# A change to a kernel

A Trainium2 kernel in raw Bass. Each change is traced through the code before it is run; then its result is given, and at the end why.

## The inputs

From the reference program:

~~~python
D_MODEL = 1024
BATCH = 1
SEQ = 512
DEPTH = 2
N_META = 16
H_A = 4
QK_NOPE = 128
QK_ROPE = 64
V_DIM = 128
Q_LORA = 256
KV_LORA = 128
ROPE_THETA = 10000.0
Q_BLOCK = 128
H_B = 8
N_B = 64
RW = H_B * N_B
DECAY_LORA = 64
AAA_LORA = 64
GATE_LORA = 128
VRES_LORA = 32
RWKV_GN_EPS = 64e-5
MIX = H_A * V_DIM + RW
MLA_COLS = Q_LORA + KV_LORA + QK_ROPE
RWKV_COLS = 3 * RW + 2 * DECAY_LORA + 2 * AAA_LORA + GATE_LORA
IN_COLS = MLA_COLS + RWKV_COLS
N_GROUPS = 4
EXPERTS_PER_GROUP = 8
N_EXPERTS = N_GROUPS * EXPERTS_PER_GROUP
TOP_K = 2
E_HID = 256
MOE_BLOCK = 128
DN_ALPHA = (2 * DEPTH) ** 0.25
DN_BETA = (8 * DEPTH) ** -0.25
LN_EPS = 1e-5
RMS_EPS = 1e-6
DEPTH_2 = 1
CTX_LEN = 256
GRID_W = 64
HEAD_DIM = 64
BRANCH_WIDTH = 512
N_BRANCH = 3
A_HEADS = 8
A_KV_HEADS = 2
WINDOW = 128
B_HEADS = 8
B_KV_HEADS = 2
C_HEADS = 4
C_DK = 128
C_DV = 128
CHUNK = 64
BLOCK = 128
D_FF = 2816
CONV_W = 3
AXIS_ROPE_DIM = HEAD_DIM // 2
N_MOD = 6
EPS = 1e-6
NEG_BIG = -1e30
def setup_inputs(seed=0):
    out = dict(first_inputs(seed))
    for name, value in second_inputs(seed + 1).items():
        if name != "x":
            out[name + "_2"] = value
    return out
def setup_inputs(seed=0):
    import zlib
    import numpy as np
    out = dict(_drawn_inputs(seed))
    spreads = {}
    factors = {'mla_q_norm': 7.266,
     'mla_kv_norm': 4.391,
     'mla_out_norm': 6.364,
     'rwkv_w2': 3.988,
     'rwkv_k_k': 8.0,
     'rwkv_k_a': 4.52,
     'rwkv_gn_g': 8.0,
     'rwkv_gn_b': 8.0,
     'rwkv_v0': 2.859,
     'moe_b_group': 8.0,
     'moe_b_expert': 8.0,
     'ctx_2': 4.554,
     'b_mod_2': 2.849,
     'norm_mix_2': 7.13,
     'norm_ffn_2': 9.616,
     'sink_a_2': 8.0,
     'qn_b_2': 8.0,
     'kn_b_2': 8.0,
     'gn_c_2': 8.0,
     'b_dw_2': 22.762}
    for name, (base, spread) in spreads.items():
        noise = np.random.default_rng([zlib.crc32(name.encode()), seed]).standard_normal(out[name].shape)
        drawn = base * np.exp(spread * noise) if base else spread * noise
        out[name] = jnp.asarray(drawn.astype(out[name].dtype))
    for name, factor in factors.items():
        out[name] = (out[name] * factor).astype(out[name].dtype)
    return out
~~~

## The kernel

This version passes the check below. Parts that the changes do not touch are left out, as marked.

~~~python
from contextlib import ExitStack
import numpy as np
import concourse.bass as bass
from concourse import mybir
P = 128
D = 1024
KD = D // P
SEQ, META = 512, 16
T = SEQ + META
TC = 88
NC1 = T // TC
HT = T // 2
LAYERS = 2
H_A, NOPE, ROPE, VD = 4, 128, 64, 128
Q_LORA, KV_LORA = 256, 128
H_B, N_B = 8, 64
RW = H_B * N_B
RT = RW // P
# ... lines 19 to 37 left out
WC = 48
WN = T // WC
WLEVELS = 6
# ... lines 41 to 56 left out
PARAMS1 = [("q_norm", 2), ("kv_norm", 1), ("out_norm", 4), ("mu_prev", UT), ("mu_next", UT),
           ("w0", 2 * RT), ("a0", 2 * RT), ("k_k", RT), ("k_a", RT), ("r_k", RT), ("gn_g", RT),
# ... lines 59 to 154 left out
def linear(k, name, strips, evac, on="vector", before=()):
    nc, ps = k.nc, k.ps
    tiles = [(s, key, outs) for s, (_, ts) in enumerate(strips) for key, outs in ts]
    upto = np.cumsum([len(ts) for _, ts in strips]).tolist()
    loads = [len(ld) for ld, _ in strips]
    with k.stage(f"{name}_w_even", f"{name}_w_odd", f"{name}_product", f"{name}_emptied",
# ... lines 161 to 188 left out
        def empty(eng):
            chain = Chain(eng, steps)
            for t, (s, key, outs) in enumerate(tiles):
                if t:
                    eng.wait_ge(emptied, t)
                eng.wait_ge(product, t + 1)
                evac(eng, chain, key, 2 * (t % 4)).then_inc(emptied, 1)
        if on == "vector":
            block.vector(empty)
        else:
            block.scalar(empty)
# ... lines 200 to 206 left out
def layer_norm(k, z, gain, bias, out, scratch, stat):
    nc, ps, cst = k.nc, k.ps, k.cst
    mean_w = k.ones_d
    with k.stage("ln_summed", "ln_centred", "ln_squared", "ln_root", "ln_scale", "ln_chain",
                 "ln_act") as (block, summed, centred, squared, root, scaled, steps, acts):
# ... lines 212 to 226 left out
        def _(dve):
# ... lines 228 to 232 left out
            dve.wait_ge(root, 1)
# ... lines 234 to 238 left out
        def _(act):
# ... lines 240 to 243 left out
            act.activation(split2(stat), ps[:, 2:4, 0:HT], ACT.Sqrt,
                           bias=k.eps("ln")).then_inc(root, 1)
# ... lines 246 to 255 left out
        last = pe.matmul(k.ps[32 * q:32 * q + 2, bank, 0:256], lhsT=k.c_silu[:, i, :],
                         rhs=tile[:, q * 256:(q + 1) * 256], start=(i == 0), stop=(i == KD - 1))
    return last
def turn_mods(k, pe, flat, bank, n=0):
# ... lines 260 to 265 left out
def turned_mods(k, v, bank, n=0):
# ... lines 267 to 269 left out
def mod_bias(k, g):
    b0 = COL2["b_mod"] + g * KD
    return k.par2[:, b0:b0 + KD].rearrange("p (q m) -> p q m", q=4)
# ... lines 273 to 276 left out
def prelude(k, a):
    nc, ps = k.nc, k.ps
# ... lines 279 to 286 left out
    with ExitStack() as tmp:
# ... lines 288 to 301 left out
        with k.stage("blanked", "consts_in", "par_in", "pos_in", "pos_set", "c_done", "ps_clear", "centred", "emb_squared", "emb_inverted", "late_clear",
# ... lines 303 to 333 left out
            def _(gp):
                gp.iota(pos[:, 0:META], pattern=[[1, META]], base=-META, channel_multiplier=0).then_inc(pos_set, 1)
                gp.memset(k.level[:, :, :, :], 0).then_inc(blanked, 1)
# ... lines 337 to 453 left out
def rms_scale(k, name, parts, width, ones, eps, scratch, stat):
    nc, ps = k.nc, k.ps
# ... lines 456 to 458 left out
    with k.stage(f"{name}_squared", f"{name}_summed", f"{name}_root", f"{name}_chain") as (
            block, squared, summed, root, steps):
        @block.vector
        def _(dve):
            for q, (n, i, t) in enumerate(flat):
                dve.tensor_tensor(scratch[:, q, 0:cols], t, t, ALU.mult).then_inc(squared, 1)
            for n in range(len(parts)):
                dve.wait_ge(root, n + 1)
                dve.reciprocal(stat[:, n, 0:cols], stat[:, n, 0:cols]).then_inc(steps, 1)
        @block.tensor
        def _(pe):
            q = 0
            for n, ts in enumerate(parts):
                pe.wait_ge(squared, q + len(ts))
                if n >= 4:
                    pe.wait_ge(root, n - 3)
# ... lines 475 to 482 left out
        def _(act):
            for n in range(len(parts)):
                act.wait_ge(summed, n + 1)
                act.activation(split2(stat[:, n, 0:cols]),
                               ps[:, 2 * (n % 4):2 * (n % 4) + 2, 0:half], ACT.Sqrt,
                               bias=k.eps(eps), scale=1.0 / width).then_inc(root, 1)
def rope(k, name, tiles, rot, cos, sin, tmp):
    nc, ps = k.nc, k.ps
# ... lines 491 to 513 left out
def mix_in(k, a, li):
    nc, ps = k.nc, k.ps
# ... lines 516 to 519 left out
    with ExitStack() as tmp:
# ... lines 521 to 549 left out
        with k.stage("par_in", "uq_in", "win_odd", "win_even", "rest_in", "grid_in", "lat_made", "lat_kept", "squared",
                     "summed", "root", "normed_in", "slot_made", "dve_emptied", "act_emptied", "filled", "emptied",
                     "padded", "scored", "peaked", "weighed", "normed", "turned", "kept", "valued", "stored", "keep_set",
                     "mix_chain", "act_chain") as (
                block, par_in, uq_in, win_odd, win_even, rest_in, grid_in, lat_made, lat_kept, squared, summed, root,
# ... lines 555 to 558 left out
            def _(sp):
# ... lines 560 to 579 left out
                for b in (0, N_B):
# ... lines 581 to 585 left out
                for s in range(1, UT // PER):
# ... lines 587 to 591 left out
                    if s == 2:
                        for half in (0, N_B):
                            at = slice(half, half + WC)
                            for n, src in enumerate(("k_low", "k_up", "k_low")):
                                sp.dma_start(k.level[at, :, n, :], a[src][0:WC, 0:WLEVELS, 0:WC]).then_inc(grid_in, 16)
# ... lines 597 to 603 left out
            def _(pe):
# ... lines 605 to 607 left out
                        for h in range(2):
                            for i in range(part * KD // 2, (part + 1) * KD // 2):
                                last = pe.matmul(ps[:, 2 * m + h, 0:HT], lhsT=k.mla_w[:, i, m * P:(m + 1) * P],
                                                 rhs=k.h[:, i, h * HT:(h + 1) * HT], start=(i == 0), stop=(i == KD - 1))
                        if part:
                            last.then_inc(lat_made, 1)
                def fill(x):
                    m, h = x // 2, x % 2
                    s, o = m // PER, m % PER * P
                    pe.wait_ge(win_in[s % 2], 16 * (s // 2 + 1))
                    if x:
                        pe.wait_ge(emptied, x)
                    else:
                        pe.wait_ge(lat_kept, 4)
                    for i in range(KD):
                        last = pe.matmul(ps[:, 7, 0:HT], lhsT=ring[(s + 1) % 2][:, i, o:o + P],
                                         rhs=k.h[:, i, h * HT:(h + 1) * HT], start=(i == 0), stop=(i == KD - 1))
                    last.then_inc(filled, 1)
                def sums(bank, tiles):
                    pe.wait_ge(squared, tiles[-1] + 1)
                    for h in range(2):
                        for n in tiles:
                            last = pe.matmul(ps[:, bank + h, 0:HT], lhsT=k.ones[:, :],
                                             rhs=sq[:, n, h * HT:(h + 1) * HT], start=(n == tiles[0]),
                                             stop=(n == tiles[-1]))
                    last.then_inc(summed, 1)
                fill(0)
                fill(1)
                sums(0, (0, 1))
                sums(2, (2,))
                fill(2)
                fill(3)
                pe.wait_ge(uq_in, 16 * 5)
                for t, (kind, m) in enumerate(slots):
                    if t == 0:
                        pe.wait_ge(normed_in, 2)
                    if kind == "k":
                        pe.wait_ge(normed_in, 3)
                    if kind == "r":
                        pe.wait_ge(dve_emptied, (1, 2, 6)[m])
                    if t >= 3:
                        eng, n = emptied_upto(t - 3)
                        pe.wait_ge(act_emptied if eng else dve_emptied, n)
                    o = two(t)
                    if kind == "v":
                        last = pe.matmul(ps[0:TC, 2 * (t % 3), 0:H_A * VD], lhsT=lat[:, 2, m * TC:(m + 1) * TC],
                                         rhs=wk[:, :, NOPE:NOPE + VD], start=True, stop=True)
                    else:
                        for h in range(2):
                            hs = slice(h * HT, (h + 1) * HT)
                            if kind == "q":
                                for i in range(2):
                                    last = pe.matmul(o[:, h, :], lhsT=w_uq[:, i, m * P:(m + 1) * P],
                                                     rhs=lat[:, i, hs], start=(i == 0), stop=(i == 1))
                            elif kind == "r":
                                last = pe.matmul(o[:, h, :], lhsT=k.rot1[:, :], rhs=turning[m][:, hs],
                                                 start=True, stop=True)
                            else:
                                last = pe.matmul(o[:, h, :], lhsT=wk[:, m, 0:NOPE], rhs=lat[:, 2, hs],
                                                 start=True, stop=True)
                    last.then_inc(slot_made, 1)
                fill(4)
                fill(5)
                pe.wait_ge(dve_emptied, sum(not x for x in by_act))
                pe.wait_ge(act_emptied, sum(by_act))
                def plain(i):
                    h, j = unit(i)
                    if i >= 2:
                        pe.wait_ge(weighed, i - 1)
                    for half in range(2):
                        pe.matmul(ps[0:TC, 2 * (i % 2) + half, 0:HT], lhsT=q[:, h, j * TC:(j + 1) * TC],
                                  rhs=kn[:, h, half * HT:(half + 1) * HT], start=True, stop=False)
# ... lines 680 to 724 left out
            def _(act):
# ... lines 726 to 728 left out
                for n, width in enumerate((Q_LORA, KV_LORA)):
                    act.wait_ge(summed, n + 1)
                    act.activation(split2(st[:, n, :]), ps[:, 2 * n:2 * n + 2, 0:HT], ACT.Sqrt, bias=k.eps("rms"),
                                   scale=1.0 / width).then_inc(root, 1)
# ... lines 733 to 754 left out
                                   ps[0:TC, 4:6, 0:HT].rearrange("p b (n q) -> p b n q", n=3),
                                   ACT.Copy).then_inc(kept, 1)
                for p in range(PAIRS):
                    weigh(2 * p)
                    if p:
                        keep(2 * p - 2)
                    weigh(2 * p + 1)
                    if p:
                        keep(2 * p - 1)
                keep(U - 2)
                keep(U - 1)
            @block.vector
            def _(dve):
                chain = Chain(dve, steps)
                dve.memset(pad[:, 0:1], 0.0).then_inc(padded, 1)
                dve.memset(pad[:, T + 1:T + 2], 0.0).then_inc(padded, 1)
                dve.wait_ge(padded, 2)
                dve.wait_ge(par_in, 16)
                c0, c1 = COL1["mu_prev"], COL1["mu_next"]
                chain(dve.tensor_tensor(k.keep[:, :], k.par1[:, c0:c0 + UT], k.par1[:, c1:c1 + UT], ALU.add))
                chain(dve.tensor_scalar(k.keep[:, :], k.keep[:, :], -1.0, 1.0, ALU.mult, ALU.add))
                for n in range(3):
                    dve.wait_ge(lat_kept, n + 1)
                    dve.tensor_tensor(sq[:, n, :], lat[:, n, :], lat[:, n, :], ALU.mult).then_inc(squared, 1)
                def empty(x):
                    m, h = x // 2, x % 2
                    dve.wait_ge(filled, x + 1)
                    dve.tensor_copy(pad[:, 1 + h * HT:1 + (h + 1) * HT], ps[:, 7, 0:HT]).then_inc(emptied, 1)
                    if h:
                        u = k.u[:, m, :]
                        dve.wait_ge(emptied, x + 1)
                        chain(dve.tensor_scalar(u, pad[:, 1:T + 1], k.keep[:, m:m + 1], None, ALU.mult))
                        chain(dve.scalar_tensor_tensor(u, pad[:, 0:T], k.p1("mu_prev", m), u, ALU.mult, ALU.add))
                        chain(dve.scalar_tensor_tensor(u, pad[:, 2:T + 2], k.p1("mu_next", m), u, ALU.mult, ALU.add))
                empty(0)
                for n in range(2):
                    dve.wait_ge(root, n + 1)
                    chain(dve.reciprocal(st[:, n, :], st[:, n, :]))
                    for i in ((0, 1), (2,))[n]:
                        gain = k.p1("q_norm", i) if i < 2 else k.p1("kv_norm")
                        dve.scalar_tensor_tensor(lat[:, i, :], lat[:, i, :], gain, st[:, n, :], ALU.mult,
                                                 ALU.mult).then_inc(normed_in, 1)
                    empty(n + 1)
                for t, (kind, m) in enumerate(slots):
                    if by_act[t]:
                        continue
                    dve.wait_ge(slot_made, t + 1)
                    if kind == "q":
                        dve.tensor_copy(split2(q[:, m, :]), two(t)).then_inc(dve_emptied, 1)
                    else:
                        x = turning[m]
                        chain(dve.tensor_tensor(split2(sq[:, m, :]), two(t), split2(k.sin[:, :]), ALU.mult))
                        chain(dve.tensor_tensor(x, x, k.cos[:, :], ALU.mult))
                        dve.tensor_tensor(x, x, sq[:, m, :], ALU.add).then_inc(dve_emptied, 1)
                    if t == 0:
                        empty(3)
                dve.wait_ge(dve_emptied, sum(not x for x in by_act))
                empty(4)
                empty(5)
                def peak(i):
                    m = small[:, i % 4, 0:1]
                    dve.wait_ge(scored, i + 1)
                    chain(dve.tensor_reduce(m, ps[0:TC, 2 * (i % 2):2 * (i % 2) + 2, 0:HT], AX.XY, ALU.max))
                    dve.tensor_scalar(m, m, -scale, None, ALU.mult).then_inc(peaked, 1)
                def norm(i):
                    s = small[:, i % 4, 1:2]
                    dve.wait_ge(weighed, i + 1)
                    chain(dve.reciprocal(s, s))
                    dve.tensor_scalar(pw[:, i % 4, :], pw[:, i % 4, :], s, None, ALU.mult).then_inc(normed, 1)
                def store(x):
                    h, half = piece(x)
                    dve.wait_ge(valued, x + 1)
                    dve.tensor_copy(k.att[:, h, half * HT:(half + 1) * HT], ps[:, 6, 0:HT]).then_inc(stored, 1)
                for p in range(PAIRS):
                    empty(EARLY + 2 * p)
                    peak(2 * p)
                    peak(2 * p + 1)
                    norm(2 * p)
                    norm(2 * p + 1)
                    empty(EARLY + 2 * p + 1)
# ... lines 835 to 838 left out
def rwkv_prep(k, a, li, key, v, decay_in, rate_in, gate_in, kk, sig, rate, y):
    nc, ps = k.nc, k.ps
    E, LOW = 64, 32
    with ExitStack() as tmp:
# ... lines 843 to 852 left out
        spread = sb("spread", [P, H_B, N_B])
        eps = sb("prep_eps", [P, 1])
        root = sb("prep_root", [P, T])
# ... lines 856 to 864 left out
        with k.stage("low_in", "v_out", "v_in", "tanh_made", "gate_made", "att_squared", "keyed", "summed", "rooted",
# ... lines 866 to 884 left out
            def _(gp):
# ... lines 886 to 890 left out
                for i in range(RT):
                    c = H_A + 2 * i
                    gp.tensor_copy(sel[:, H_A + i, :, c:c + 2],
                                   k.ones_h[:, None, 0:P:N_B].to_broadcast([P, 2, 2])).then_inc(sel_set, 1)
# ... lines 895 to 899 left out
                gp.tensor_copy(spread[:, :, :], few[:, H_A:H_A + H_B, None].to_broadcast([P, H_B, N_B])
# ... lines 901 to 903 left out
            def _(pe):
# ... lines 905 to 913 left out
                def operands(kind, d, m):
# ... lines 915 to 923 left out
                    if kind == "kk":
                        return spread[b, 2 * m:2 * m + 2, :].rearrange("p b n -> p (b n)"), root[b, :]
                    return few[b, m:m + 1].to_broadcast([H_A + H_B, P]), root[b, :]
# ... lines 927 to 959 left out
            def _(act):
                act.activation(decay_in, decay_in, ACT.Tanh).then_inc(tanh_made, 1)
                for t, (kind, d, m) in enumerate(slots):
                    if not by_act[t]:
                        continue
                    if t == MIX:
                        act.wait_ge(summed, 1)
                        act.wait_ge(eps_set, 2)
                        act.activation(split2(root[:, :]), ps[:, 6:8, 0:HT], ACT.Sqrt, bias=eps[:, 0:1]
# ... lines 969 to 974 left out
                    else:
                        dst, name = (rate, "a0") if kind == "rate" else (sig, "w0")
# ... lines 977 to 982 left out
            def _(dve):
# ... lines 984 to 1000 left out
                dve.reciprocal(root[:, :], root[:, :]).then_inc(inverted, 1)
# ... lines 1002 to 1017 left out
    nc, ps = k.nc, k.ps
# ... lines 1019 to 1032 left out
def wkv(k, a, r, key, v, kk, sig, rate, y):
    nc, ps = k.nc, k.ps
    R = WC + N_B
    LAST = WLEVELS - 1
    CHAINS, STEPS, GAP, RING = 2 * WN, 16, 4, 4
    with ExitStack() as tmp:
# ... lines 1039 to 1041 left out
        state = [sb(f"state{d}", [P, RT, N_B]) for d in range(2)]
# ... lines 1043 to 1046 left out
        side = [sb(f"side{d}", [P, RT, 2 * N_B]) for d in range(2)]
        rn = [sb(f"rn{d}", [R, RT, N_B]) for d in range(2)]
        uv = [sb(f"uv{z}", [R, 2, RT, N_B]) for z in range(RING)]
        e_end = [sb(f"e_end{z}", [P, RT, 1]) for z in range(RING)]
        kaprho = [sb(f"kaprho{z}", [P, RT, 2, WC]) for z in range(RING)]
        tok = [sb(f"tok{z}", [R, 2, RT, N_B]) for z in range(RING)]
        by = [[sb(f"by{b}{z}", [R, RT, 2, WC]) for z in range(RING)] for b in range(2)]
        inv = [sb(f"inv{z}", [P, 2, RT, WC]) for z in range(RING)]
        nt = [sb(f"nt{z}", [R, RT, WC]) for z in range(RING)]
# ... lines 1056 to 1065 left out
        ROWS_OF = [slice(0, N_B), slice(N_B, P)]
        OWN = [slice(0, WC), slice(N_B, R)]
        OTHER = [slice(N_B, R), slice(0, WC)]
        def heads():
            for f in range(RT):
                for b in range(2):
                    yield f, b, ROWS_OF[b], OWN[b]
# ... lines 1073 to 1076 left out
        with k.stage("y_cleared", "cleared", "side_blank", "v_turned", "v_kept", "uv_set", "keyed", "decays", "staged", "paired",
# ... lines 1078 to 1092 left out
            def _(gp):
# ... lines 1094 to 1103 left out
                for c, p in woven():
                    z, d = c % RING, c % 2
                    if p == 0:
# ... lines 1107 to 1111 left out
                        for b in range(2):
                            rows = ROWS_OF[b]
                            gp.tensor_tensor(side[d][rows, :, OWN[b]], cut(kk, c)[rows], cut(rate[d], c)[rows],
                                             ALU.mult).then_inc(keyed, 1)
                            gp.wait_ge(keyed, 4 * c + 2 * b + 1)
                            gp.tensor_tensor(side[d][rows, :, OTHER[b]], kh[d][rows, :, :], cut(key, c)[rows],
# ... lines 1118 to 1121 left out
                        gp.tensor_copy(inv[z][:, :, :, :].rearrange("p x f n -> p (x f) n"),
# ... lines 1123 to 1127 left out
                        for b in range(2):
                            gp.memset(uv[z][OWN[b], b, :, :], 0.0).then_inc(uv_set, 1)
                            gp.wait_ge(uv_set, 4 * c + 2 * b + 1)
                            gp.tensor_copy(uv[z][OTHER[b], b, :, :], v_tok[OTHER[b], chunk(c), :].rearrange(
# ... lines 1132 to 1134 left out
            def _(act):
# ... lines 1136 to 1139 left out
                for c, p in woven():
# ... lines 1141 to 1154 left out
                    elif p == 1:
                        for b, bank in enumerate((bank_b(c, 1), bank_a(c + 1))):
                            act.wait_ge(turned, 2 * c + b + 1)
                            act.activation(tok[z][:, b, :, :].rearrange("p f n -> p (f n)"),
                                           ps[0:R, bank, 0:RT * N_B], ACT.Copy).then_inc(tok_kept, 1)
                    elif 3 <= p < 13 and p % 2:
                        level = (p - 1) // 2
                        act.wait_ge(x_made[z], WLEVELS * n + level + 1)
                        act.activation(nt[z][:, :, :], ps[0:R, bank_a(c), 0:RT * WC].rearrange(
                            "p (f n) -> p f n", f=RT), ACT.Copy).then_inc(x_kept[z], 1)
                    elif p == 13:
                        act.wait_ge(right, c + 1)
                        act.activation(rn[d][:, :, :].rearrange("p f n -> p (f n)"),
                                       ps[0:R, bank_b(c, 0), 0:RT * N_B], ACT.Copy,
                                       scale=-1.0).then_inc(right_kept, 1)
                    elif p == 14:
                        act.wait_ge(solved, c + 1)
                        for b in range(2):
                            act.activation(uv[z][OWN[b], b, :, :].rearrange("p f n -> p (f n)"),
                                           ps[OWN[b], bank_b(c, 1), 0:RT * N_B], ACT.Copy).then_inc(u_kept, 1)
            @block.tensor
            def _(pe):
                for i in range(WN):
                    for f, b, hb, hw in heads():
                        last = pe.matmul(ps[OTHER[b], i // 2,
                                            (i % 2) * RW // 2 + f * N_B:(i % 2) * RW // 2 + (f + 1) * N_B],
                                         lhsT=v[hb, f, i * WC:(i + 1) * WC], rhs=k.ident[hb, hb],
# ... lines 1182 to 1186 left out
                for c, p in woven():
                    z, d, n = c % RING, c % 2, c // RING
                    i = chunk(c)
                    a0, b0, b1 = bank_a(c), bank_b(c, 0), bank_b(c, 1)
                    if p == 1:
                        if c >= RING:
                            pe.wait_ge(y_kept, c - RING + 1)
                            pe.wait_ge(state_kept, c - RING + 1)
                            pe.wait_ge(grafted[z], WLEVELS * n)
                        pe.wait_ge(staged, c + 1)
                        pe.wait_ge(paired, c + 1)
                        if c >= 1:
                            pe.wait_ge(tok_kept, 2 * c)
                        for f, b, hb, hw in heads():
                            last = pe.matmul(ps[0:R, (a0, b0)[b], f * 2 * WC:(f + 1) * 2 * WC],
                                             lhsT=side[d][hb, f, 0:R],
                                             rhs=kaprho[z][hb, f, :, :].rearrange("p x n -> p (x n)"),
                                             start=True, stop=True)
                            if f == RT - 1:
                                last.then_inc(crossed, 1)
                        if c >= 3:
                            pe.wait_ge(grafted[(c - 3) % RING], WLEVELS * ((c - 3) // RING + 1))
                        for f, b, hb, hw in heads():
                            last = pe.transpose(ps[0:R, (b1, bank_a(c + 1))[b], f * N_B:(f + 1) * N_B],
                                                side[d][hb, f, 0:R], k.ident[hb, hb])
                            if f == RT - 1:
                                last.then_inc(turned, 1)
                    elif p == 2:
                        pe.wait_ge(masked, 2 * c + 2)
                        for f, b, hb, hw in heads():
                            last = pe.matmul(ps[hw, a0, f * WC:(f + 1) * WC], lhsT=by[b][z][hw, f, 0, :],
                                             rhs=k.ident[hw, hw], start=True, stop=True)
                        last.then_inc(x_made[z], 1)
                    elif p < 13 and p % 2:
                        level = (p - 1) // 2
                        pe.wait_ge(grafted[z], WLEVELS * n + level)
                        for f, b, hb, hw in heads():
                            last = pe.matmul(ps[hw, a0, f * WC:(f + 1) * WC], lhsT=by[b][z][hw, f, 0, :],
                                             rhs=inv[z][hw, 0, f, :], start=True, stop=True)
                        last.then_inc(x_made[z], 1)
                    elif 3 < p < 13:
                        level = (p - 2) // 2
                        pe.wait_ge(x_kept[z], LAST * n + level)
                        if level < LAST:
                            for f, b, hb, hw in heads():
                                pe.matmul(ps[hw, a0, f * WC:(f + 1) * WC], lhsT=inv[z][hw, 1, f, :],
                                          rhs=nt[z][hw, f, :], start=True, stop=True)
                        for f, b, hb, hw in heads():
                            last = pe.matmul(ps[hw, a0, (RT + f) * WC:(RT + f + 1) * WC], lhsT=nt[z][hw, f, :],
                                             rhs=inv[z][hw, 1, f, :], start=True, stop=True)
                        last.then_inc(y_made[z], 1)
                    elif p == 13:
                        pe.wait_ge(masked, 2 * min(c + 3, CHAINS))
                        if c >= 2:
                            pe.wait_ge(state_kept, c - 1)
                            pe.wait_ge(y_kept, c - 1)
                        pe.wait_ge(uv_set, 4 * c + 4)
                        for f, b, hb, hw in heads():
                            pe.matmul(ps[hw, b0, f * N_B:(f + 1) * N_B], lhsT=kaprho[z][hb, f, 0, :],
                                      rhs=state[d][hb, f, :], start=(f == 0), stop=False)
                        for f, b, hb, hw in heads():
                            last = pe.matmul(ps[hw, b0, f * N_B:(f + 1) * N_B], lhsT=by[b][z][:, f, 0, :],
                                             rhs=uv[z][:, b, f, :], start=False, stop=(f == RT - 1))
                        last.then_inc(right, 1)
                    elif p == 14:
                        pe.wait_ge(tok_kept, 2 * min(c + 3, CHAINS))
                        pe.wait_ge(right_kept, c + 1)
                        pe.wait_ge(grafted[z], WLEVELS * (n + 1))
                        for f, b, hb, hw in heads():
                            last = pe.matmul(ps[hw, b1, f * N_B:(f + 1) * N_B], lhsT=inv[z][hw, 1, f, :],
                                             rhs=rn[d][hw, f, :], start=True, stop=True)
                        last.then_inc(solved, 1)
                    elif p == 15:
                        pe.wait_ge(u_kept, 2 * c + 2)
                        for f, b, hb, hw in heads():
                            pe.matmul(ps[hb, b1, f * WC:(f + 1) * WC], lhsT=state[d][hb, f, :],
                                      rhs=kaprho[z][hb, f, 1, :], start=(f == 0), stop=False)
                        for f, b, hb, hw in heads():
                            last = pe.matmul(ps[hb, b0, f * N_B:(f + 1) * N_B], lhsT=tok[z][:, b, f, :],
                                             rhs=uv[z][:, b, f, :], start=True, stop=True)
                        last.then_inc(grown, 1)
                        for f, b, hb, hw in heads():
                            last = pe.matmul(ps[hb, b1, f * WC:(f + 1) * WC], lhsT=uv[z][:, b, f, :],
                                             rhs=by[b][z][:, f, 1, :], start=False, stop=(f == RT - 1))
                        last.then_inc(out_made, 1)
            @block.vector
            def _(dve):
                chain = Chain(dve, steps)
                c0 = COL1["k_a"]
                dve.tensor_scalar(one_less[:, :], k.par1[:, c0:c0 + RT], -1.0, 1.0, ALU.mult,
                                  ALU.add).then_inc(cleared, 1)
                for d in range(2):
                    dve.memset(state[d][:, :, :], 0.0)
                    one = WC if d else 0
                    last = dve.memset(e_pos[d][:, :, one:one + 1], 1.0)
                last.then_inc(cleared, 1)
                dve.wait_ge(cleared, 2)
                for c, p in woven():
                    z, d, n = c % RING, c % 2, c // RING
                    a0, b0, b1 = bank_a(c), bank_b(c, 0), bank_b(c, 1)
                    if p == 0:
                        dve.wait_ge(decays, 3 * c + 3)
                        if c >= RING:
                            dve.wait_ge(out_made, c - RING + 1)
                        dve.wait_ge(keyed, 4 * c + 4)
                        wide = side[d][:, :, :].rearrange("p f (x n) -> p f x n", x=2)[:, :, :, 0:WC]
                        dve.tensor_tensor(wide, wide, e_neg[d][:, :, None, :].to_broadcast([P, RT, 2, WC]),
                                          ALU.mult).then_inc(staged, 1)
                        dve.tensor_tensor(kaprho[z][:, :, 0, :], cut(kk, c), e_pos[d][:, :, d:d + WC], ALU.mult)
                        dve.tensor_tensor(kaprho[z][:, :, 1, :], cut(r, c), e_pos[d][:, :, 1 - d:1 - d + WC],
                                          ALU.mult).then_inc(paired, 1)
                    elif p == 1:
                        for b, bank in enumerate((a0, b0)):
                            dve.wait_ge(crossed, 2 * c + b + 1)
                            dve.tensor_tensor(
                                by[b][z][:, :, :, :].rearrange("p f x n -> p f (x n)"),
                                ps[0:R, bank, 0:RT * 2 * WC].rearrange("p (f n) -> p f n", f=RT),
                                k.tri2[0:R, 2 * d + b, :, :].rearrange("p x n -> p (x n)")[:, None, :].to_broadcast(
                                    [R, RT, 2 * WC]), ALU.mult).then_inc(masked, 1)
                    elif p == 2:
                        dve.wait_ge(inv_set, c + 1)
                        dve.wait_ge(masked, 2 * c + 2)
                        for b in range(2):
                            dve.copy_predicated(
                                inv[z][OWN[b], 1, :, :],
                                k.level[OWN[b], 0, d + 1, None, :].to_broadcast([WC, RT, WC]),
                                by[b][z][OWN[b], :, 0, :])
                        dve.wait_ge(x_made[z], WLEVELS * n + 1)
                        dve.copy_predicated(
                            inv[z][0:R, 0, :, :], k.level[0:R, 0, d, None, :].to_broadcast([R, RT, WC]),
                            ps[0:R, a0, 0:RT * WC].rearrange("p (f n) -> p f n", f=RT)).then_inc(grafted[z], 1)
                    elif 3 < p < 13 and p % 2 == 0:
                        level = (p - 2) // 2
                        dve.wait_ge(y_made[z], LAST * n + level)
                        if level < LAST:
                            dve.copy_predicated(
                                inv[z][0:R, :, :, :],
                                k.level[0:R, level, d:d + 2, None, :].to_broadcast([R, 2, RT, WC]),
                                ps[0:R, a0, 0:2 * RT * WC].rearrange("p (x f n) -> p x f n", x=2, f=RT)
                            ).then_inc(grafted[z], 1)
                        else:
                            dve.copy_predicated(
                                inv[z][0:R, 1, :, :], k.level[0:R, level, d + 1, None, :].to_broadcast([R, RT, WC]),
                                ps[0:R, a0, RT * WC:2 * RT * WC].rearrange("p (f n) -> p f n", f=RT)
                            ).then_inc(grafted[z], 1)
                    elif p == 15:
                        dve.wait_ge(grown, c + 1)
                        dve.wait_ge(out_made, c + 1)
                        chain(dve.tensor_tensor(state[d][:, :, :], state[d][:, :, :],
                                                ps[:, b0, 0:RT * N_B].rearrange("p (f n) -> p f n", f=RT),
                                                ALU.add))
                        dve.tensor_tensor(state[d][:, :, :], state[d][:, :, :],
                                          e_end[z][:, :, :].to_broadcast([P, RT, N_B]),
                                          ALU.mult).then_inc(state_kept, 1)
                        if c >= 1:
                            dve.wait_ge(y_kept, c)
                        dve.tensor_tensor(cut(y, c), cut(y, c),
                                          ps[:, b1, 0:RT * WC].rearrange("p (f n) -> p f n", f=RT),
                                          ALU.add).then_inc(y_kept, 1)
def mix_close(k, a, li, r, key, v, rate, sig, kk, y, gate_in):
    nc, ps = k.nc, k.ps
    bonus, sq, s = sig[0], sig[1], kk
    with ExitStack() as tmp:
# ... lines 1350 to 1354 left out
        root = sb("gn_root", [H_B, T])
# ... lines 1356 to 1369 left out
        with k.stage("att_w0", "att_w1", "y_w", "sel_set", "spread_set", "pool_chain", "slot_made", "emptied", "gn_squared",
# ... lines 1371 to 1383 left out
            def _(gp):
                gp.memset(sel[:, :, :], 0.0).then_inc(pool_steps, 1)
                gp.wait_ge(pool_steps, 1)
                for i in range(RT):
                    gp.tensor_copy(sel[:, i, 2 * i:2 * i + 2], k.ones_h[:, 0:P:N_B]).then_inc(sel_set, 1)
                for i in range(RT):
                    gp.tensor_copy(spread[:, i, :].rearrange("p (b n) -> p b n", b=2),
                                   k.ident[0:H_B, 2 * i:2 * i + 2, None].to_broadcast([H_B, 2, N_B])
                                   ).then_inc(spread_set, 1)
            @block.tensor
            def _(pe):
# ... lines 1395 to 1408 left out
                for t, (kind, n) in enumerate(slots):
# ... lines 1410 to 1425 left out
                    for h in range(2):
# ... lines 1427 to 1432 left out
                        elif kind == "scale":
                            last = pe.matmul(o, lhsT=spread[:, n, :], rhs=root[:, hs], start=True, stop=True)
# ... lines 1435 to 1451 left out
                for f in range(KD):
                    pe.wait_ge(act_steps, f + 1)
                    for h in range(2):
                        last = pe.matmul(ps[N_B * h:N_B * h + NR, 2, 0:HT], lhsT=k.router[:, f, :],
# ... lines 1456 to 1458 left out
            def _(act):
# ... lines 1460 to 1463 left out
                act.activation(split2(root[:, :]), ps[0:H_B, 6:8, 0:HT], ACT.Sqrt, bias=k.eps("gn")[0:H_B],
                               scale=1.0 / N_B).then_inc(gn_rooted, 1)
# ... lines 1466 to 1475 left out
            def _(dve):
                chain = Chain(dve, steps)
                def empty(kind, n):
                    t = at(kind, n)
                    dve.wait_ge(slot_made, t + 1)
                    if t:
                        dve.wait_ge(emptied, t)
                    o = two(t)
                    if kind == "mean":
                        last = dve.scalar_tensor_tensor(split2(y[:, n, :]), o, -1.0 / N_B, split2(y[:, n, :]),
                                                        ALU.mult, ALU.add)
                    elif kind == "bonus":
                        last = dve.tensor_tensor(split2(bonus[:, n, :]), o, split2(v[:, n, :]), ALU.mult)
                    elif kind == "scale":
                        chain(dve.scalar_tensor_tensor(split2(y[:, n, :]), split2(y[:, n, :]), k.p1("gn_g", n), o,
                                                       ALU.mult, ALU.mult))
                        last = dve.scalar_tensor_tensor(y[:, n, :], y[:, n, :], k.p1("gn_b", n), bonus[:, n, :],
                                                        ALU.add, ALU.add)
                    elif kind == "gate":
                        last = dve.tensor_tensor(split2(y[:, n, :]), o, split2(y[:, n, :]), ALU.mult)
                    elif kind == "att":
                        last = dve.scalar_tensor_tensor(split2(k.h[:, n, :]), split2(k.h[:, n, :]), ALPHA, o,
                                                        ALU.mult, ALU.add)
                    else:
                        last = dve.tensor_tensor(split2(k.h[:, n, :]), split2(k.h[:, n, :]), o, ALU.add)
                    last.then_inc(emptied, 1)
# ... lines 1502 to 1508 left out
                for i in range(RT):
                    empty("mean", i)
                bonus_input(0)
                bonus_input(1)
                empty("att", 0)
                bonus_input(2)
                empty("att", 1)
                bonus_input(3)
                for i in range(RT):
                    empty("bonus", i)
                dve.wait_ge(gn_rooted, 1)
                dve.reciprocal(root[:, :], root[:, :]).then_inc(gn_inverted, 1)
                for kind, n in slots[at("att", 2):]:
                    empty(kind, n)
# ... lines 1523 to 1532 left out
                for b in (0, N_B):
# ... lines 1534 to 1549 left out
        of = slice(i, i + KD // 2)
# ... lines 1551 to 1555 left out
    nc, ps = k.nc, k.ps
# ... lines 1557 to 1572 left out
def route(k, a, li, rt, gate, dest, slots, owner, turns_left):
    nc, ps = k.nc, k.ps
# ... lines 1575 to 1583 left out
    one = sb("one", [TC, 8, NC1, 1])
    ohg = sb("oh_group", [TC, NC1, GROUPS])
    oh = [sb(f"oh{n}", [TC, NC1, PER_GROUP]) for n in range(2)]
    both = [sb(f"assigned{n}", [TC, NC1, EXPERTS]) for n in range(2)]
# ... lines 1588 to 1606 left out
    with k.stage("logits_made", "h_turned", "h_kept", "h_stored", "g_shifted", "g_exp", "e_shifted", "e_exp",
# ... lines 1608 to 1627 left out
        def _(pe):
            for j in range(NC1):
                of = slice(N_B * (2 * j // NC1), N_B * (2 * j // NC1) + NR)
# ... lines 1631 to 1766 left out
    nc, ps = k.nc, k.ps
# ... lines 1768 to 1991 left out
def combine(k, a, li, cb, gate, dest):
    nc, ps = k.nc, k.ps
# ... lines 1994 to 2000 left out
    with k.stage(*landed_names, "first_weighted", "weighted", "summed", "meant", "squared", "rooted", "inverted",
# ... lines 2002 to 2063 left out
        def _(act):
# ... lines 2065 to 2073 left out
            def root(j):
# ... lines 2075 to 2086 left out
            for j in range(NC1):
                square(j)
                root(j)
# ... lines 2090 to 2137 left out
    nc, ps = k.nc, k.ps
# ... lines 2139 to 2169 left out
def scale_inputs(k, a, t, x, mod, gain, hl, hc, w_in, ring, ring_in):
    nc, ps = k.nc, k.ps
# ... lines 2172 to 2178 left out
    with k.stage(*[f"late_in{i}" for i in range(KD)], "streamed", "strip_kept", "strip_turned", "ctx_landed", "squared", "squared_ctx", "summed", "summed_ctx", "root", "root_ctx",
# ... lines 2180 to 2182 left out
        (streamed, strip_kept, strip_turned, ctx_landed, squared, squared_ctx, summed, summed_ctx, root, root_ctx,
# ... lines 2184 to 2227 left out
        def _(act):
# ... lines 2229 to 2231 left out
            for j in range(CT):
# ... lines 2233 to 2237 left out
                if j == 0:
                    act.wait_ge(summed, 1)
                    act.activation(st[:, :], ps[:, 0, 0:SEQ], ACT.Sqrt, bias=k.eps("rms"),
                                   scale=1.0 / D).then_inc(root, 1)
# ... lines 2242 to 2251 left out
        def _(dve):
# ... lines 2253 to 2256 left out
            dve.wait_ge(root, 1)
# ... lines 2258 to 2276 left out
    nc, ps = k.nc, k.ps
# ... lines 2278 to 2283 left out
    tiles = ([("q", 1, m, 1) for m in range(4)] + [("k", n, 0, c) for n in (1, 0) for c in range(2)]
             + [("q", 0, m, 1) for m in range(4)] + [("v", 0, j, 1) for j in range(ST)])
# ... lines 2286 to 2423 left out
def branch_attention(k, a, at, w_in, hl, hc, q, kt, v, ys, cq, lf, cv, gate_w, gate_w_in):
    nc, ps = k.nc, k.ps
# ... lines 2426 to 2472 left out
    with k.stage("tables_in", "wc_even", "wc_odd", "scored", "peaked", "weighed", "sunk", "normed", "turned",
# ... lines 2474 to 2602 left out
        def _(dve):
# ... lines 2604 to 2640 left out
            def empty(t):
                _, kind, c, m = fills[t]
                dve.wait_ge(filled, t + 1)
                if kind == "q":
                    dst, src = cq[:, 2 * c + m, :], ps[:, 7, :]
                else:
                    dst, src = dest[kind][:, m, 256 * c:256 * (c + 1)], ps[:, 7, 0:256]
                dve.tensor_copy(dst, src).then_inc(emptied, 1)
# ... lines 2649 to 2668 left out
            for i in range(N):
# ... lines 2670 to 2674 left out
                if first % 2:
                    empty(first // 2)
                if i + 1 < N:
                    norm(i + 1)
                for x in range(first + 1, halves_by[i]):
                    if x % 2:
                        empty(x // 2)
            store(BLOCKS - 1)
def gated_scan(k, a, t, w_in, hl, q, lf, v, yc, cg, gate_w, gate_w_in, first_w, close_in):
    nc, ps = k.nc, k.ps
# ... lines 2685 to 2689 left out
    after = [sb(f"after{d}", [P, P]) for d in D2]
    level = [sb(f"level{d}", [P, 8, P]) for d in D2]
# ... lines 2692 to 2727 left out
    with k.stage("spans_in", "bound_in", "wcg_in0", "wcg_in1", "gate_made", "gate_kept", "q_ready", "prepared",
# ... lines 2729 to 2739 left out
        def _(sp):
# ... lines 2741 to 2743 left out
            for d in D2:
                sp.dma_start(after[d][:, :], a["k_after"][d]).then_inc(spans_in, 16)
                sp.dma_start(spans[d][:, :, :], a["k_spans"][d]).then_inc(spans_in, 16)
                sp.dma_start(level[d][:, :, :], a["k_level"][d]).then_inc(spans_in, 16)
# ... lines 2748 to 2906 left out
                act.activation(soft_of(r, d), soft_of(r, d), ACT.Ln, bias=k.eps("one")).then_inc(soft_log, 1)
                act.wait_ge(lifted, 2 * r + d + 1)
                act.activation(lift_of(r, d), lift_of(r, d), ACT.Ln, bias=k.eps("one")).then_inc(lift_log, 1)
# ... lines 2910 to 2966 left out
        def _(dve):
# ... lines 2968 to 2975 left out
            def weigh(r, d, by):
                dve.wait_ge(ahead_exp, 2 * r + d + 1)
                dve.wait_ge(kc_made, 2 * r + d + 1)
                dve.tensor_tensor(k_of(r, d), k_of(r, d), by, ALU.mult).then_inc(weighed, 1)
# ... lines 2980 to 3017 left out
            for i in range(N + 2):
# ... lines 3019 to 3030 left out
                if 1 <= i <= N:
# ... lines 3032 to 3035 left out
                    dve.tensor_tensor(g[(i - 1) % 2][:, :, :].rearrange("p (b l) n -> p b (l n)", b=2), ps[:, 4:6, :],
                                      level[d][:, :, :].rearrange("p (b l) n -> p b (l n)", b=2),
# ... lines 3038 to 3084 left out
def close(k, a, tl, w_in, hl, hc, ys, mod, gain, x, first_w, close_in):
    nc, ps = k.nc, k.ps
    RING, STRIP, H = 5, 256, SEQ // 2
# ... lines 3088 to 3093 left out
    sums = [sb(f"w_sums{z}", [P, 3, 4 * P]) for z in range(2)]
# ... lines 3095 to 3103 left out
    sq, root, sq_end, rows = up, up[:, 4:8, :], hl, acc
# ... lines 3105 to 3114 left out
    loads, item, users, strips, at = [], {}, [], [], {}
# ... lines 3116 to 3120 left out
        at[kind, n, s] = len(strips)
# ... lines 3122 to 3177 left out
    with k.stage("p6_made", "p7_made", "p3_made", "made", "p1_kept", "split", "t_made", "u2_made", "u34_made",
# ... lines 3179 to 3327 left out
        def _(act):
# ... lines 3329 to 3352 left out
            for j, (kind, n, s, *_) in enumerate(strips):
# ... lines 3354 to 3365 left out
                if j == 0:
                    for h in range(4):
                        act.wait_ge(c_summed, h + 1)
                        act.activation(root[:, h, :], ps[:, 4 + h, :], ACT.Sqrt, bias=k.eps("rms"),
# ... lines 3370 to 3409 left out
        def _(dve):
# ... lines 3411 to 3456 left out
            def finish(j):
# ... lines 3458 to 3462 left out
                if kind == "up":
                    a0, a1 = acc[:, 2 * s, :], acc[:, 2 * s + 1, :]
                    dve.wait_ge(gate_kept, j // 2 + 1)
                    if n == 0:
                        dve.tensor_tensor(a0, a0, g0, ALU.mult)
# ... lines 3468 to 3473 left out
                    dve.tensor_tensor(a0, a0, t0, ALU.add)
# ... lines 3475 to 3516 left out
            def scale_c(h):
                dve.wait_ge(c_root, h + 1)
                chain(dve.reciprocal(root[:, h, :], root[:, h, :]))
                chain(dve.scalar_tensor_tensor(yc[:, h, :], yc[:, h, :], k.p2("gn_c"), root[:, h, :],
# ... lines 3521 to 3580 left out
        k.ps = k.top.enter_context(nc.psum_tensor("ps", [P, 8, 512], F32))
# ... lines 3582 to 3605 left out
def first_block(k, a):
    nc = k.nc
    with ExitStack() as s1:
# ... lines 3609 to 3611 left out
        k.level = k.sb("level", [P, WLEVELS, 3, WC], I32, stack=s1)
# ... lines 3613 to 3616 left out
        k.router_b = k.sb("router_b", [N_B + NR, 1], stack=s1)
        k.logits_t = k.sb("logits_t", [N_B + NR, HT], stack=s1)
        k.before = k.sb("before", [TC, TC], stack=s1)
# ... lines 3620 to 3643 left out
def _shape_constants():
# ... lines 3645 to 3647 left out
    inv = np.float32(10000.0) ** (-np.arange(0, ROPE, 2, dtype=np.float32) / np.float32(ROPE))
    cst[:, 6] = np.tile(inv.astype(np.float32), 4)
# ... lines 3650 to 3653 left out
    half = np.arange(P) // N_B
# ... lines 3655 to 3672 left out
        same = t[:, None] // (2 * s) == t[None, :] // (2 * s)
# ... lines 3674 to 3699 left out
    spans, level = np.zeros((P, 8, P), np.float32), np.zeros((P, 8, P), np.float32)
    for l in range(LEVELS2):
# ... lines 3702 to 3704 left out
        level[:, l] = (s // (2 * w) == m // (2 * w)) & (s // w % 2 == 0) & (m // w % 2 == 1)
    spans[:, 7] = s <= m
    level[:, 7] = s == m
    c["k_spans"] = np.stack([spans, spans[::-1, :, ::-1]])
    c["k_level"] = np.stack([level, level[::-1, :, ::-1]])
    after = (s > m).astype(np.float32)
# ... lines 3711 to 3715 left out
def kernel(**inputs):
# ... lines 3717 to 3721 left out
    names1 = {"q_norm": "mla_q_norm", "kv_norm": "mla_kv_norm", "out_norm": "mla_out_norm",
              "mu_prev": "rwkv_mu_prev", "mu_next": "rwkv_mu_next", "w0": "rwkv_w0", "a0": "rwkv_a0",
# ... lines 3724 to 3728 left out
    two = lambda v: np.concatenate([v, v], axis=-1)
# ... lines 3730 to 3751 left out
~~~

## The check

Each version is built for the chip and then run in the instruction-level simulator with its race detector on. The run must end, and the outputs must be finite and agree with the reference within bounds. A version can fail by a data race, a semaphore race, a deadlock, NaN or inf, wrong values, a read of memory that it has not written, or a refusal by the build. The simulator fills memory that was never written with NaN and refuses most reads of bytes that still belong to an earlier tile.

## Change 1, to the kernel above

~~~diff
--- before.py
+++ after.py
@@ -1221,19 +1221,19 @@
                         level = (p - 1) // 2
                         pe.wait_ge(grafted[z], WLEVELS * n + level)
                         for f, b, hb, hw in heads():
-                            last = pe.matmul(ps[hw, a0, f * WC:(f + 1) * WC], lhsT=by[b][z][hw, f, 0, :],
+                            last = pe.matmul(ps[OTHER[b], a0, f * WC:(f + 1) * WC], lhsT=by[b][z][hw, f, 0, :],
                                              rhs=inv[z][hw, 0, f, :], start=True, stop=True)
                         last.then_inc(x_made[z], 1)
                     elif 3 < p < 13:
                         level = (p - 2) // 2
                         pe.wait_ge(x_kept[z], LAST * n + level)
-                        if level < LAST:
-                            for f, b, hb, hw in heads():
-                                pe.matmul(ps[hw, a0, f * WC:(f + 1) * WC], lhsT=inv[z][hw, 1, f, :],
-                                          rhs=nt[z][hw, f, :], start=True, stop=True)
                         for f, b, hb, hw in heads():
-                            last = pe.matmul(ps[hw, a0, (RT + f) * WC:(RT + f + 1) * WC], lhsT=nt[z][hw, f, :],
-                                             rhs=inv[z][hw, 1, f, :], start=True, stop=True)
+                            far = OTHER[b]
+                            if level < LAST:
+                                pe.matmul(ps[hw, a0, f * WC:(f + 1) * WC], lhsT=inv[z][far, 1, f, :],
+                                          rhs=nt[z][far, f, :], start=True, stop=True)
+                            last = pe.matmul(ps[far, a0, (RT + f) * WC:(RT + f + 1) * WC], lhsT=nt[z][far, f, :],
+                                             rhs=inv[z][far, 1, f, :], start=True, stop=True)
                         last.then_inc(y_made[z], 1)
                     elif p == 13:
                         pe.wait_ge(masked, 2 * min(c + 3, CHAINS))
@@ -1242,10 +1242,10 @@
                             pe.wait_ge(y_kept, c - 1)
                         pe.wait_ge(uv_set, 4 * c + 4)
                         for f, b, hb, hw in heads():
-                            pe.matmul(ps[hw, b0, f * N_B:(f + 1) * N_B], lhsT=kaprho[z][hb, f, 0, :],
+                            pe.matmul(ps[OTHER[b], b0, f * N_B:(f + 1) * N_B], lhsT=kaprho[z][hb, f, 0, :],
                                       rhs=state[d][hb, f, :], start=(f == 0), stop=False)
                         for f, b, hb, hw in heads():
-                            last = pe.matmul(ps[hw, b0, f * N_B:(f + 1) * N_B], lhsT=by[b][z][:, f, 0, :],
+                            last = pe.matmul(ps[OTHER[b], b0, f * N_B:(f + 1) * N_B], lhsT=by[b][z][:, f, 0, :],
                                              rhs=uv[z][:, b, f, :], start=False, stop=(f == RT - 1))
                         last.then_inc(right, 1)
                     elif p == 14:
@@ -1253,8 +1253,9 @@
                         pe.wait_ge(right_kept, c + 1)
                         pe.wait_ge(grafted[z], WLEVELS * (n + 1))
                         for f, b, hb, hw in heads():
-                            last = pe.matmul(ps[hw, b1, f * N_B:(f + 1) * N_B], lhsT=inv[z][hw, 1, f, :],
-                                             rhs=rn[d][hw, f, :], start=True, stop=True)
+                            far = OTHER[b]
+                            last = pe.matmul(ps[hw, b1, f * N_B:(f + 1) * N_B], lhsT=inv[z][far, 1, f, :],
+                                             rhs=rn[d][far, f, :], start=True, stop=True)
                         last.then_inc(solved, 1)
                     elif p == 15:
                         pe.wait_ge(u_kept, 2 * c + 2)
@@ -1308,7 +1309,7 @@
                         dve.wait_ge(masked, 2 * c + 2)
                         for b in range(2):
                             dve.copy_predicated(
-                                inv[z][OWN[b], 1, :, :],
+                                inv[z][OTHER[b], 1, :, :],
                                 k.level[OWN[b], 0, d + 1, None, :].to_broadcast([WC, RT, WC]),
                                 by[b][z][OWN[b], :, 0, :])
                         dve.wait_ge(x_made[z], WLEVELS * n + 1)
~~~

### Trace

1. The diff, all inside `wkv`, with `OWN = [0:48, 64:112]`, `OTHER = [64:112, 0:48]`, `R = 112`, `hw = OWN[b]`.
- Hunk 1a (PE, odd p from 3 to 11): the output in bank `a0` moves to `OTHER[b]`. The operands stay at `hw`.
- Hunk 1b (PE, even p from 4 to 12): two loops merge and read `inv[z][far, 1]` and `nt[z][far]`. The first product goes to `hw`, the second to `far`.
- Hunk 2 (PE, p = 13): both groups in bank `b0` write `OTHER[b]`.
- Hunk 3 (PE, p = 14): reads `inv[z][far, 1]` and `rn[d][far]`, output in `b1` stays at `hw`.
- Hunk 4 (DVE, p = 2): the `copy_predicated` output becomes `inv[z][OTHER[b], 1]`. Mask and data stay at `OWN[b]`.
No wait, increment or allocation changes.

2. Does each head's data stay consistent? Take b = 0, own rows 0:48, far rows 64:112.
- p = 2: DVE puts `by[0][z][0:48, :, 0, :]` into `inv[z][64:112, 1]`. PE still writes `ps[hw, a0]`, copied to `inv[z][0:R, 0]` row for row, so slot 0 of head 0 is in 0:48.
- p = 3, level 1: `by[0][0:48]` times `inv[0:48, 0]` lands in `ps[64:112, a0]`. ACT copies `ps[0:R, bank_a(c), 0:RT * WC]` to `nt[z]`, so head 0's `nt` is in 64:112.
- p = 4, level 1: `inv[64:112, 1]` with `nt[64:112]` gives columns 0:192 on 0:48 and columns 192:384 on 64:112. The DVE graft sends x = 0 to slot 0 on 0:48 and x = 1 to slot 1 on 64:112.
- p = 7 and 8, level 3: the same pattern. p = 12, level 5 = `LAST`: only the second product, grafted into `inv[z][0:R, 1]`.
- For b = 1 the halves mirror.
Slot 0 lives on `OWN`, slot 1 and `nt` live on `OTHER`, at every level.

3. Do the masks and the start value depend on the half? `k.level[at, :, n, :]` is loaded `for half in (0, N_B)` from the same `a[src][0:WC, 0:WLEVELS, 0:WC]`, so rows 0:48 equal rows 64:112. Rows 48:64 hold the zeros of `gp.memset(k.level...)`, so gap rows are never grafted. The source of `gp.tensor_copy(inv[z][:, :, :, :]...)` is left out; its destination covers all 128 partitions and both slots, behind `inv_set`. The masks are symmetric across the halves.

4. Hunks 2 and 3. Head 0's right side lands in `ps[64:112, b0]`, ACT copies `ps[0:R, bank_b(c, 0)]` into `rn[d]`, and p = 14 reads `rn[d][64:112]` with `inv[z][64:112, 1]`. The result returns to `ps[0:48, b1]`, which `uv[z][OWN[b], b]` reads. The Trainium skill, PSUM — Partial Sum Buffer, says a first matmul clears the written-bits over the bank on the quadrants it writes. Order at p = 13: (f0, b0) starts quadrants 2-3, (f0, b1) starts quadrants 0-1, and f = 1..3 overwrite cleared columns. The second loop accumulates. The two groups stay in disjoint quadrants.

5. Unwritten reads. The set of partitions written per bank is {0:48, 64:112} at each changed step, before and after the change. The rows of `nt`, `rn` and `inv` read at `far` are covered by full `0:R` copies. No new byte is read ahead of its writer.

6. Semaphores. For c = 0: `x_made[0]` reaches 1 at p = 2, then 2..6, which is `WLEVELS`. `y_made[0]` counts 1..5 = `LAST`. For c = 4 (z = 0, n = 1) the waits are `6 + level + 1` and `5 + level`. The increment stays on the last matmul of each loop, and the Trainium skill, TensorE: Matmul & The Clock Gate, says matmuls start and end in program order. At p = 3 PE waits on `grafted[z] >= 6n + 1`, the last DVE instruction of p = 2, as before. p = 4 reads `inv[far, 1]` behind `x_kept`, which follows that chain. The counts are untouched.

7. Row tiles sharing a bank. The PSUM rules say two row tiles of one tiling mode writing one bank × quadrant together collide, and matmul order alone does not separate them. In hunk 1b, bank `a0`, level below `LAST`:
- (f0, b0): row tile 64 writes quadrants 0-1, columns 0:48, then quadrants 2-3, columns 192:240.
- (f0, b1): row tile 0 writes quadrants 2-3, columns 0:48, then quadrants 0-1, columns 192:240.
- (f1, b0): row tile 64 writes quadrants 0-1 again.
Adjacent matmuls from row tiles 64 and 0 therefore hit the same bank × quadrant with no wait between them. In the old loops, row tile 0 wrote only quadrants 0-1 and row tile 64 only 2-3. This hazard is new, and it arises on every chain at p = 4, 6, 8 and 10. In hunks 1a and 3 each row tile keeps one quadrant pair. In hunk 2 the second loop uses all rows, as before.

8. Matmul legality. The tile row comes from the operands' start, the column from the output's start. Both operands share a start (0 or 64), and outputs start at 0 or 64. Positions (0, 64) and (64, 0) meet that rule.

9. Hunk 4 legality. The Trainium skill, VectorE: DVE Perf Modes, says the back end refuses `CopyPredicated` when the start partitions of its SBUF inputs differ. Mask `k.level[OWN[b]]` and data `by[b][z][OWN[b]]` both start at 0, then both at 64. Only the output starts in the other half, a 48-partition write shifted by 64. A predicated copy keeps the old output bytes by not writing them, so the output is not listed among the inputs. Whether a 48-partition output may start elsewhere, the Trainium skill does not say. This point stays open as a possible refusal, with no printed line forcing it.

10. Weighing. The values trace through consistently (steps 2 to 4), and reads and semaphores hold (steps 5 and 6). The shifted output in hunk 4 would be met first, at build, but it is only possible. The interleaving in step 7 follows from printed lines: `ps[far, a0, (RT + f) * WC:...]` from row tile 64 is followed directly by `ps[hw, a0, f * WC:...]` from row tile 0 on partitions 64:112, with nothing ordering them. It is present on every schedule from c = 0, p = 4. The forecast is a PSUM bank conflict, provided the race detector follows row tiles; if it does not, the version passes.

Verdict before the run: it fails with a data race (chance of passing: 42 in 100).

### Result

The version failed with a data race.

~~~text
PsumBankConflict: PSUM bank conflict (core 0): PE WRITE(ps) and the earlier PE WRITE(ps) both use PSUM bank 0, partitions 64-95, and nothing orders them: the earlier instruction is PE instruction #1023 and engine PE is only synchronized with PE instructions through #1021. PSUM collision: two Tensor Engine matmuls from different row tiles (stationary operands at SBUF partitions 64 and 0, tiling mode 64x64) write the same PSUM bank quadrant (partitions 64-111 and 64-111) without ordering. The PE array runs different row tiles of one tiling mode concurrently; on trn2 this is NRT error 1004 (PSUM_COLLISION) at 4 or more fp32 columns per matmul and silently wrong sums at 1-2 columns.
Prior Instruction I-3752 :  PE Matmult out=[dt.float32@ps_set+262336:[[4096, 48], [1, 48]]] in=[dt.float32@inv0_set+24768:[[384, 48], [1, 48]], dt.float32@nt0_set+12288:[[192, 48], [1, 48]]] start_tensor_calc=True stop_tensor_calc=True tile_size=(64, 64) tile_position=(64, 64) 
Current Instruction I-3753 :  PE Matmult out=[dt.float32@ps_set+262144:[[4096, 48], [1, 48]]] in=[dt.float32@nt0_set:[[192, 48], [1, 48]], dt.float32@inv0_set+192:[[384, 48], [1, 48]]] start_tensor_calc=True stop_tensor_calc=True tile_size=(64, 64) tile_position=(0, 64) 
  Fil
~~~

## Trying a fix

Step 7 found it. PE #1023, the prior instruction, is head 0's second product (row tile 64, column 192); the current one is head 1's first (row tile 0, column 0). Both write bank 0, partitions 64-111. A completion wait must separate the two sets of products.

~~~diff
--- before.py
+++ after.py
@@ -1228,9 +1228,13 @@
                         level = (p - 2) // 2
                         pe.wait_ge(x_kept[z], LAST * n + level)
+                        if level < LAST:
+                            for f, b, hb, hw in heads():
+                                far = OTHER[b]
+                                last = pe.matmul(ps[hw, a0, f * WC:(f + 1) * WC], lhsT=inv[z][far, 1, f, :],
+                                                 rhs=nt[z][far, f, :], start=True, stop=True)
+                            last.then_inc(y_made[z], 1)
+                            pe.wait_ge(y_made[z], (2 * LAST - 1) * n + 2 * level - 1)
                         for f, b, hb, hw in heads():
                             far = OTHER[b]
-                            if level < LAST:
-                                pe.matmul(ps[hw, a0, f * WC:(f + 1) * WC], lhsT=inv[z][far, 1, f, :],
-                                          rhs=nt[z][far, f, :], start=True, stop=True)
                             last = pe.matmul(ps[far, a0, (RT + f) * WC:(RT + f + 1) * WC], lhsT=nt[z][far, f, :],
                                              rhs=inv[z][far, 1, f, :], start=True, stop=True)
@@ -1319,5 +1323,5 @@
                     elif 3 < p < 13 and p % 2 == 0:
                         level = (p - 2) // 2
-                        dve.wait_ge(y_made[z], LAST * n + level)
+                        dve.wait_ge(y_made[z], (2 * LAST - 1) * n + min(2 * level, 2 * LAST - 1))
                         if level < LAST:
                             dve.copy_predicated(
~~~

Within each loop a row tile keeps one quadrant pair, and the wait orders the swap between loops. y_made[z] now rises twice at levels 1 to 4 and once at level 5, nine per chain; PE waits 9n + 2 * level - 1, DVE 9n + 2 * level, or 9n + 9 last. Other swaps sit behind x_kept, grafted or u_kept. The risks are a left-out use of y_made and a later hidden fault; a pass is likely. Chance of passing: 85 in 100.

The patched version passed the check.

The run confirms the split loops, the `y_made` counts and the layout that swaps halves; the patched version was not run on a chip. It cures the fault, giving up the merged loop and any overlap between the two sets. "must separate" is too strong: separate banks would also do. "Other swaps sit behind x_kept, grafted or u_kept" omits `masked` (p = 2, 13) and `tok_kept` (p = 1, 14). The new counts rest on no left-out line using `y_made`, which the printed code cannot show; the pass speaks for it. No other printed place needs mending.

## Why change 1 failed

The rule stands in the message and in the PSUM page cited in step 4: different row tiles of one tiling mode may not write one bank × quadrant at once, even on disjoint columns. Before the change, operands and outputs of these loops both sat at `hw`, so each row tile kept its own quadrants and queue order sufficed.

A run on a chip would meet the fault too: that page reports error 1004 from 4 fp32 columns per matmul, and these write 48.

The trace in hindsight. Step 7 decided it and holds. The first result settles step 10's doubt, since the detector follows row tiles. It also settles step 9's: the build accepted the shifted `copy_predicated` output. The patched version keeps that output and passed, which bears out the values of steps 2 to 4 and the sufficiency of the start value that step 3 took from a left-out source. The shifted output was not tried on a chip.

To carry over. When a change moves a tiled matmul's output or operands to other quadrants, or merges matmul loops, list row tile, bank and quadrant for consecutive matmuls. Two different row tiles of one tiling mode on one bank × quadrant need a wait or an explicit drain between them, whatever their columns.
